# A change to a kernel

A Trainium2 kernel in raw Bass. Each change is traced through the code before it is run; then its result is given, and at the end why.

## The inputs

From the reference program:

~~~python
D_MODEL = 1024
BATCH = 1
SEQ = 256
DEPTH = 2
CHUNK = 64
N_MIXERS = 4
Q_BLOCK = 128
EPS = 1e-6
GMLP_CHUNK = 128
GMLP_WIDTH = 1024
GMLP_GROUPS = 8
GMLP_GROUP_DIM = GMLP_WIDTH // GMLP_GROUPS
DIFF_HEADS = 8
DIFF_HEAD_DIM = 64
DIFF_V_DIM = 2 * DIFF_HEAD_DIM
FOX_HEADS = 16
FOX_HEAD_DIM = 64
RNN_WIDTH = 1280
RNN_BLOCKS = 16
RNN_BLOCK_DIM = RNN_WIDTH // RNN_BLOCKS
RNN_CONV = 4
RGLRU_C = 8.0
D_FF = 2816
FFN_CONV = 3
REL_BUCKETS = 32
REL_MAX_DIST = 128
N_A = (DEPTH - 0 + N_MIXERS - 1) // N_MIXERS
N_B = (DEPTH - 1 + N_MIXERS - 1) // N_MIXERS
N_C = (DEPTH - 2 + N_MIXERS - 1) // N_MIXERS
N_D = (DEPTH - 3 + N_MIXERS - 1) // N_MIXERS
DEPTH_2 = 1
D_MIX = D_MODEL
MLA_HEADS = 8
MLA_NOPE = 64
MLA_ROPE = 32
MLA_V = 64
MLA_Q_RANK = 384
MLA_KV_RANK = 256
ROPE_BASE = 10000.0
MOBA_HEADS = 8
MOBA_HEAD_DIM = 64
MOBA_BLOCK = 256
MOBA_TOPK = 3
FFN_RES = 0.5
NEG_INF = -1e30
D_IN = sum(IN_SPLITS)
D_CAT = MLA_HEADS * MLA_V + MOBA_HEADS * MOBA_HEAD_DIM
def setup_inputs(seed=0):
    out = dict(first_inputs(seed))
    for name, value in second_inputs(seed + 1).items():
        if name != "x":
            out[name + "_2"] = value
    return out
def setup_inputs(seed=0):
    import zlib
    import numpy as np
    out = dict(_drawn_inputs(seed))
    spreads = {}
    factors = {'ffn_conv_b': 4.255,
     'ffn1_norm_2': 8.0,
     'mix_norm_2': 8.0,
     'mla_q_norm_2': 8.0,
     'mla_kv_norm_2': 8.0,
     'ffn2_norm_2': 23.134,
     'final_norm_2': 7.412}
    for name, (base, spread) in spreads.items():
        noise = np.random.default_rng([zlib.crc32(name.encode()), seed]).standard_normal(out[name].shape)
        drawn = base * np.exp(spread * noise) if base else spread * noise
        out[name] = __import__('jax').numpy.asarray(drawn.astype(out[name].dtype))
    for name, factor in factors.items():
        out[name] = (out[name] * factor).astype(out[name].dtype)
    return out
~~~

## The kernel

This version passes the check below. Parts that the changes do not touch are left out, as marked.

~~~python
import math
from contextlib import ExitStack
import concourse.bass as bass
from concourse import mybir
F32 = mybir.dt.float32
F32R = mybir.dt.float32r
I32 = mybir.dt.int32
ALU = mybir.AluOpType
ACT = mybir.ActivationFunctionType
AX_X = mybir.AxisListType.X
P = 128
T = 256
TT = T // P
D = 1024
KT = D // P
FF = 2816
NF = FF // P
W = 1024
RING = 6
EPS = 1e-6
# ... lines 21 to 27 stand in the diff
LAMBDA_INIT = 0.8 - 0.6 * math.exp(-0.3 * 1)
REL = 384
# ... lines 30 to 32 left out
DIFF = FFN0 + 3 * NF
FFN1 = DIFF + 4 * KT
FFN2 = FFN1 + 3 * NF
MIX = FFN2 + 3 * NF
# ... lines 37 to 49 left out
K_ID, K_PERM, K_MASK, K_INV = 0, P, 2 * P, 2 * P + SC
N_CST = K_INV + 1
PRE_G = [C_NORM, C_NORM + 2 * KT, C_NORM + 4 * KT, C_NORM + 6 * KT,
# ... lines 53 to 61 left out
def build_program(nc, io):
    with ExitStack() as ctx:
        def sb(name, shape, dt=F32):
            return ctx.enter_context(nc.sbuf_tensor(name, shape, dt))
        def ps(name, shape):
            return ctx.enter_context(nc.psum_tensor(name, shape, F32))
        def sem(name):
            return ctx.enter_context(nc.semaphore(name))
# ... lines 70 to 75 left out
        AH = sb("a_high", [P, KT, T], F32R)
        AL = sb("a_low", [P, KT, T], F32R)
        c4h = sb("c4_high", [P, T], F32R)
        c4l = sb("c4_low", [P, T], F32R)
        sq = sb("sq", [P, KT, T])
        big1 = sb("big1", [P, 2048])
        big2 = sb("big2", [P, 2048])
        big3 = sb("big3", [P, 2048])
        wa = sb("wa", [P, 2, 2, SC])
        wb = sb("wb", [P, 2, 2, SC])
        wc = sb("wc", [P, 2, 2, SC])
        qk = sb("qk", [P, 2, 2, T])
# ... lines 88 to 94 stand in the diff
        ones = sb("ones", [P, P])
        rbc = sb("rbc", [P, T])
        rt = sb("rt", [P, TT])
        diag = sb("diag", [P, 4, P])
# ... lines 99 to 105 stand in the diff
        lnr = sb("lnr", [P, TT])
        nm, sm, rs = (sb(n, [P, 2, 4]) for n in ("nm", "sm", "rs"))
        lamc = sb("lamc", [P, 2])
        ss = sb("ss", [P, TT, HEADS])
        ssd = sb("ssd", [P, TT, HEADS])
        ssr = sb("ssr", [P, TT, HEADS])
        lamrow = sb("lamrow", [P, 4, DIFF_D])
        lams = sb("lams", [P, 4])
        subg = sb("subg", [P, 1])
# ... lines 115 to 117 left out
        G = ps("G", [P, 2, 512])
        Y = ps("Y", [P, KT, T])
        Z = ps("Z", [P, 512])
        PB = ps("PB", [P, 512])
        Yb = Y[:].rearrange("p (b j) t -> p b (j t)", b=4)
        ident = cst[:, K_ID:K_ID + P]
        vg = big1[:].rearrange("p (t c) -> p t c", t=TT)
        u8 = big2[:].rearrange("p (k t) -> p k t", k=KT)
        wsT = big3[:, 0:D]
        off = big3[:, D:2 * D].rearrange("p (g t) -> p g t", g=KT)
        bsrow = wc[:].rearrange("p a b c -> p (a b c)")[:, 0:D]
        otok = big2[:].rearrange("p (t e d) -> p t e d", t=TT, e=HEADS)
        mobaV = big1[:, 0:1024].rearrange("p (t c) -> p t c", t=TT)
        mlaV = big1[:, 1024:2048].rearrange("p (t c) -> p t c", t=TT)
        qT = big2[:].rearrange("p (e t) -> p e t", e=HEADS)
        kT = big3[:].rearrange("p (e t) -> p e t", e=HEADS)
# ... lines 134 to 142 stand in the diff
        CH = [AH[:, k, :] for k in range(4)] + [c4h[:]]
        CL = [AL[:, k, :] for k in range(4)] + [c4l[:]]
        ld = [sem(f"landed{s}") for s in range(RING)]
        hi = sem("high_split")
        lo = sem("low_split")
        used = sem("panels_used")
        x_in = [sem(f"x_in{k}") for k in range(4)]
        par_in, cst_in, ws_in, rel_in, pos_in, lam_in, out_sem = (
            sem(n) for n in ("par_in", "cst_in", "ws_in", "rel_in", "pos_in", "lam_in", "out_stored"))
        consts = sem("consts_set")
        ws_masked, rowsum_r, off_r = sem("ws_masked"), sem("rowsum_r"), sem("off_r")
        relt_ps, relt_r, rel_wr, rel_rd, bias_r = (
            sem(n) for n in ("relt_ps", "relt_r", "rel_written", "rel_read", "bias_r"))
        pos_r, ang_r, sin_r, tab_r, dist_r = (sem(n) for n in ("pos_r", "ang_r", "sin_r", "tables_r", "dist_r"))
# ... lines 157 to 162 left out
        xr, cv0, cva, cv, ac_r, pr, hh, hl = (
            sem(n) for n in ("ffn_in", "tap2", "tap1", "conv_r", "gated", "product", "hid_high", "hid_low"))
        vg_r, mv_s, lnsd_r, vhat_r, ug_r, u_r, m_r, vp_r, s_r = (
            sem(n) for n in ("vg_r", "mean_var", "lnsd_r", "vhat_r", "ug_r", "u_r", "mixed_r", "vp_r", "s_r"))
        ah, al = sem("a_high_r"), sem("a_low_r")
        v_r, qk_r, sc_r, nm_r, ex_r, at_r, T_r, pt_r, pv_r, ov_r, ss_r, ot_r = (
            sem(n) for n in ("v_r", "qk_r", "scores_r", "negmax_r", "exp_r", "attn_r", "turned", "turned_r",
                             "pv_r", "ov_r", "ss_r", "out_turned"))
# ... lines 171 to 178 stand in the diff
        scratch_ap = scratch.ap()
        block = ctx.enter_context(nc.Block())
        def linker(eng, s):
            n = [0]
            def link(ins):
                n[0] += 1
# ... lines 185 to 191 stand in the diff
        @block.sync
        def _(sp):
            panels = io["panels"]
            def load(n, j):
                sp.dma_start(raw[:, j, :], panels[n]).then_inc(ld[j], 16)
# ... lines 197 to 204 stand in the diff
                    sp.wait_ge(lo, i * RING + (j + 1 - RING))
                    load(i * RING + j, j)
            for n in range(turns * RING, PANELS):
                sp.wait_ge(lo, n + 1 - RING)
# ... lines 209 to 214 left out
        def _(pool):
            link = linker(pool, pc)
# ... lines 217 to 241 left out
            for bits in (6, 15, 24, None):
                part = rest if bits is None else math.floor(rest * 2.0 ** bits) / 2.0 ** bits
# ... lines 244 to 247 left out
            for q, c0, n in ((0, 0, P), (1, P, T)):
# ... lines 249 to 253 left out
                link(g.tensor_scalar(tmp[:, 0:n], d, 0.0, 2.0, ALU.max, ALU.mult))
                link(g.tensor_tensor(d, tmp[:, 0:n], d, ALU.subtract))
            g.tensor_tensor(dist[:], dist[:], cst[:, K_MASK:K_MASK + SC], ALU.subtract).then_inc(dist_r, 1)
# ... lines 257 to 264 stand in the diff
                    g.tensor_tensor(h[:, j, :], h[:, j, :], u8[:, j, :], ALU.add).then_inc(h_r, 1)
            for b in POST:
# ... lines 267 to 279 stand in the diff
            def split(n, j, turn):
                act.wait_ge(ld[j], turn * 16 + 16)
                s.copy(WH[:, j, :], raw[:, j, :]).then_inc(hi, 1)
            def splits(first, last):
                for n in range(first, last + 1):
                    if n >= RING:
                        act.wait_ge(used, n - RING + 1)
                    split(n, n % RING, n // RING)
            loads = [-1]
            def preload(func):
                loads[0] += 1
                s.activation(junk[:, loads[0]:loads[0] + 1], eps[:], func)
            def stat(b, post):
                k = stat_at(b, post)
                act.wait_ge(st_ms, k + 1)
                s.activation(rbc[:], PB[:, 0:T], ACT.Sqrt, bias=eps[:], scale=1.0 / D).then_inc(st_std, 1)
# ... lines 296 to 374 left out
            def exps(a):
                b = a % 2
                act.wait_ge(nm_r, a + 1)
                if a >= 2:
                    act.wait_ge(at_r, a - 1)
                for m in range(2):
                    s.activation(wb[:, b, m, 0:P], wa[:, b, m, 0:P], ACT.Exp, bias=nm[:, b, m:m + 1],
                                 accum_out=sm[:, b, m:m + 1])
                    last = s.activation(wb[:, b, m, P:SC], wa[:, b, m, P:SC], ACT.Exp, bias=nm[:, b, 2 + m:3 + m],
                                        accum_out=sm[:, b, 2 + m:3 + m])
                last.then_inc(ex_r, 1)
            def turned_out(a, m):
                act.wait_ge(T_r, seen_turns(a, m) + 1)
# ... lines 388 to 395 stand in the diff
                          io["lam"].to_broadcast([P, 4 * DIFF_D])).then_inc(lam_in, 16)
# ... lines 397 to 402 left out
            act.wait_ge(used, 2 * 4)
            for t in range(TT):
                for c in range(2):
                    s.activation(vg[:, t, c * 512:(c + 1) * 512], Yb[:, 2 * c + t, :],
                                 ACT.Gelu_apprx_tanh, scale=rt[:, t:t + 1]).then_inc(vg_r, 1)
            splits(12, 13)
# ... lines 409 to 426 stand in the diff
            preload(ACT.Exp)
            s.activation(lams[:, 2:4], lams[:, 0:2], ACT.Exp).then_inc(lam_e, 1)
# ... lines 429 to 432 left out
            act.wait_ge(used, DIFF + 8)
            for c in range(2):
# ... lines 435 to 460 stand in the diff
            ffn(2, FFN2, False)
# ... lines 462 to 479 left out
            act.wait_ge(used, B + 10)
            for t in range(TT):
                s.activation(mobaV[:, t, :], Yb[:, t, :], ACT.Copy, scale=rt[:, t:t + 1]).then_inc(v_r, 1)
            splits(B + 15, B + 18)
# ... lines 484 to 525 stand in the diff
            ffn(3, FFN3, False)
            boundary(7)
        @block.vector
        def _(dve):
            v = nc.vector
            link = linker(dve, dv)
            def split(j):
                v.tensor_tensor(WL[:, j, :], raw[:, j, :], WH[:, j, :].bitcast(F32), ALU.subtract).then_inc(lo, 1)
            def splits(first, last):
                for n in range(first, last + 1):
                    dve.wait_ge(hi, n + 1)
                    split(n % RING)
            def stat(b, post):
                k = stat_at(b, post)
                dve.wait_ge(st_std, k + 1)
                v.reciprocal(rbc[:], rbc[:]).then_inc(st_bc, 1)
                dve.wait_ge(st_bc, k + 1)
# ... lines 543 to 585 left out
            def spread(ap, n):
                return ap.unsqueeze(1).to_broadcast([ap.shape[0], n, ap.shape[1]])
# ... lines 588 to 641 left out
            def evac_qk(a, n_used, scale):
                g = a % 2 if a < HEADS else (a - 7) % 2
                dve.wait_ge(used, n_used)
                v.scalar_tensor_tensor(out=qk[:, a % 2, 0, :], in0=G[:, g, 0:T], scalar=scale, in1=rbc[:],
                                       op0=ALU.mult, op1=ALU.mult)
                v.tensor_tensor(qk[:, a % 2, 1, :], G[:, g, T:2 * T], rbc[:], ALU.mult).then_inc(qk_r, 1)
# ... lines 648 to 654 stand in the diff
                elif a < 12:
# ... lines 656 to 664 left out
            def weigh(a):
# ... lines 666 to 715 left out
            def u_pair(k):
                dve.wait_ge(used, 10 + 2 * k)
                if k >= 2:
# ... lines 719 to 728 stand in the diff
                    out=sq[:, k, :].rearrange("p (n t) -> p n t", n=2),
                    in0=Y[:, k, :].rearrange("p (n t) -> p n t", n=2),
# ... lines 731 to 754 stand in the diff
            v.tensor_scalar(subg[:], par[:, C_SUB:C_SUB + 1], 1.0 - LAMBDA_INIT, None, ALU.mult)
            ffn(0, FFN0, True)
            dve.wait_ge(lam_e, 1)
            v.scalar_tensor_tensor(out=lams[:, 0:1], in0=lams[:, 3:4], scalar=-LAMBDA_INIT, in1=lams[:, 2:3],
                                   op0=ALU.add, op1=ALU.subtract).then_inc(lam_r, 1)
# ... lines 760 to 797 stand in the diff
            ffn(2, FFN2, False)
# ... lines 799 to 801 left out
            for k in range(3):
                dve.wait_ge(used, B + 2 * k + 2)
# ... lines 804 to 819 left out
            for t in range(4):
                last = v.tensor_scalar(diag[:, t, :], ident, rtc[:, t:t + 1], None, ALU.mult)
            last.then_inc(cdiag, 1)
# ... lines 823 to 835 stand in the diff
            evac_qk(8, B + 12, DIFF_D ** -0.5)
# ... lines 837 to 842 left out
            def outs(a):
# ... lines 844 to 850 left out
                last.then_inc(ov_r, 1)
            def low_out(a):
# ... lines 853 to 870 stand in the diff
                                G[0:64, (11 + u) % 2, :].rearrange("p (m t) -> p m t", m=2),
                                spread(rkv[0:64, :], 2), ALU.mult).then_inc(mk_r, 1)
# ... lines 873 to 876 left out
            weigh(9)
# ... lines 878 to 920 stand in the diff
            ffn(3, FFN3, False)
            boundary(7)
        @block.tensor
        def _(pe):
            mm = nc.tensor.matmul
            def ready(n):
                pe.wait_ge(hi, n + 1)
                pe.wait_ge(lo, n + 1)
            def product(out, j, c, w, xh, xl, first, last, skip=False):
                mm(out, WH[:, j, c:c + w], xh, start=first, stop=False, skip_group_check=skip)
                mm(out, WH[:, j, c:c + w], xl, start=False, stop=False, skip_group_check=skip)
                return mm(out, WL[:, j, c:c + w], xh, start=False, stop=last, skip_group_check=skip)
            def tile_out(n, j, out):
                ready(n)
                for k in range(KT):
                    last = product(out, j, k * P, P, XH[:, k, :], XL[:, k, :], k == 0, k == KT - 1)
                last.then_inc(used, 1)
# ... lines 938 to 943 left out
            def stat(b):
                pe.wait_ge(h_acc, b + 1)
                add_up(0, True, True)
# ... lines 947 to 961 left out
            def rows_step(n, k0, outs, b=None):
                ready(n)
                j = n % RING
                for k2 in range(2):
# ... lines 966 to 969 left out
                    for t in range(TT):
                        xh, xl = XH[:, k, t * P:(t + 1) * P], XL[:, k, t * P:(t + 1) * P]
                        mm(outs[t], xh, hic, start=k == 0, stop=False)
# ... lines 973 to 986 stand in the diff
                    end = product(Y[:, k, :], j, k * P, P, xh, xl, first and k % 2 == 0, last, skip=True)
                    if last and k in (1, 3, 5):
                        end.then_inc(y_bank, 1)
                end.then_inc(used, 1)
# ... lines 991 to 1025 left out
            def scores(a):
                b = a % 2
                if a < 12:
                    pe.wait_ge(qk_r, a + 1)
                for m in range(2):
                    if a < 12:
# ... lines 1032 to 1039 stand in the diff
            def turn(a, m):
                if a < HEADS:
                    pe.wait_ge(at_r, a + 1)
                else:
                    pe.wait_ge(ex_r, a + 1)
                if seen_turns(a, m):
                    pe.wait_ge(pt_r, seen_turns(a, m))
                if a >= 10 and m == 0:
                    pe.wait_ge(al, HEADS + (12 if a == 12 else a - 1))
                src = wc[:, a % 2, 0, :] if a < HEADS else wb[:, a % 2, m, :]
                for c in range(3):
                    last = nc.tensor.transpose(PB[:, c * P:(c + 1) * P], src[:, c * P:(c + 1) * P], ident)
                last.then_inc(T_r, 1)
            def weigh_values(a, m):
# ... lines 1054 to 1064 left out
                if a < HEADS or m == 1:
                    last.then_inc(pv_r, 1)
            pe.wait_ge(consts, 1)
            pe.wait_ge(rel_in, 16)
            mm(Z[0:HEADS, 0:REL], relw[:, 0:HEADS], relw[:, HEADS:HEADS + REL], start=True, stop=True)\
# ... lines 1070 to 1080 stand in the diff
                if k >= 4 and k % 2 == 0:
                    pe.wait_ge(ug_r, k // 2 - 1)
# ... lines 1083 to 1093 left out
            for k in range(KT):
                pe.wait_ge(al, k + 1)
                n = GMLP + 16 + k
                rows_into_y(n, n % RING, AH[:, k, :], AL[:, k, :], k == 0, k == KT - 1)
            post(1)
            ffn(0, FFN0, 1)
# ... lines 1100 to 1138 stand in the diff
            ffn(2, FFN2, 4)
            B = MIX
# ... lines 1141 to 1166 left out
            def moba_pair(j):
                if j == 0:
                    pe.wait_ge(cu_r, 3)
                elif j == 1:
                    pe.wait_ge(kr_r, 1)
                elif j >= 2:
                    pe.wait_ge(qk_r, HEADS + j - 1)
                for m in range(2):
                    n = B + 10 + 2 * j + m
                    tile_out(n, n % RING, G[:, (j + 1) % 2, m * T:(m + 1) * T])
# ... lines 1177 to 1207 stand in the diff
                if u % 2 == 0:
                    ready(n)
# ... lines 1210 to 1215 left out
            def mla_v():
# ... lines 1217 to 1228 left out
            def pair_out(a):
                pe.wait_ge(ov_r, a + 1)
                if a in (11, 15):
                    pe.wait_ge(al, HEADS + a)
                else:
                    pe.wait_ge(pt_r, seen_turns(a + 1, 1) + 1)
                for t in range(TT):
                    last = nc.tensor.transpose(PB[:, t * P:(t + 1) * P], otk[:, a % 2, t, :], ident)
                last.then_inc(ot_r, 1)
# ... lines 1238 to 1244 left out
            scores(8)
            moba_pair(2)
# ... lines 1247 to 1261 stand in the diff
                    pe.wait_ge(nm_r, a + 1)
                    scores(a + 1)
# ... lines 1264 to 1290 left out
def _mix_panels(w_in, w_uq, w_ukv, w_out):
    import numpy as np
    c = _feature_panels(w_in[:, 0:Q_RANK + KV_RANK])
    kr = _feature_panels(np.tile(w_in[:, 640:672], (1, 4)))
# ... lines 1295 to 1305 stand in the diff
    return np.concatenate([c, kr, mv, pairs, uq, uk, uv, rows[4:], rows[:4]])
def _cols(v):
# ... lines 1308 to 1315 left out
def _consts():
    import numpy as np
    c = np.zeros((P, N_CST), np.float32)
    c[:, K_ID:K_ID + P] = np.eye(P)
# ... lines 1320 to 1331 stand in the diff
    import concourse.bacc as _bacc
    from concourse.bass_utils import run_bass_kernel_spmd as _run
# ... lines 1334 to 1367 left out
    io = {k[3:]: nc.dram_tensor(k, v.shape, mybir.dt.from_np(v.dtype), kind="ExternalInput").ap()
          for k, v in arrays.items()}
# ... lines 1370 to 1374 left out
~~~

## The check

Each version is built for the chip and then run in the instruction-level simulator with its race detector on. The run must end, and the outputs must be finite and agree with the reference within bounds. A version can fail by a data race, a semaphore race, a deadlock, NaN or inf, wrong values, a read of memory that it has not written, or a refusal by the build. The simulator fills memory that was never written with NaN and refuses most reads of bytes that still belong to an earlier tile.

## Change 1, to the kernel above

~~~diff
--- before.py
+++ after.py
@@ -21,7 +21,7 @@
 NEG = -1.0e30
 HEADS = 8
 DIFF_D = 64
-QD = 96
+QD, RD = 96, 32
 ROT = 64
 Q_RANK, KV_RANK = 384, 256
 SC = P + T
@@ -88,7 +88,7 @@
         otk = sb("otk", [P, 2, TT, P])
         bias = sb("bias", [P, HEADS, SC])
         dist = sb("dist", [P, SC])
-        cosk, sink, cosq, sinq = (sb(n, [P, T]) for n in ("cosk", "sink", "cosq", "sinq"))
+        cosk, sink, facq = (sb(n, [P, T]) for n in ("cosk", "sink", "facq"))
         krt, rot = sb("krt", [P, T]), sb("rot", [P, T])
         par = sb("par", [P, N_PAR])
         cst = sb("cst", [P, N_CST])
@@ -99,7 +99,7 @@
         rtc = sb("rtc", [P, 4])
         stdc = sb("stdc", [P, 4])
         eps = sb("eps", [P, 1])
-        junk = sb("junk", [P, 24])
+        junk = sb("junk", [P, 32])
         lnst = sb("lnst", [P, TT, 2, 6])
         lnmv = sb("lnmv", [P, TT, 2])
         lnsd = sb("lnsd", [P, TT])
@@ -134,9 +134,7 @@
         craw = wa[:].rearrange("p a b c -> p (a b c)")[:, 0:5 * T].rearrange("p (k t) -> p k t", k=5)
         csq = wb[:].rearrange("p a b c -> p (a b c)")[:, 0:5 * T].rearrange("p (k t) -> p k t", k=5)
         sqb = sq[:].rearrange("p (b j) t -> p b (j t)", b=4)
-        qrot = sq[:, 0:2, :].rearrange("p e t -> p (e t)")
-        qraw = sq[:, 2:4, :].rearrange("p e t -> p (e t)")
-        CR, SR, rkv = sq[:, 4, :], sq[:, 5, :], sq[:, 6, :]
+        CR, rkv = sq[:, 4, :], sq[:, 6, :]
         relw = otk[:].rearrange("p a b c -> p (a b c)")[0:32, 0:HEADS + REL]
         lamp = otk[:, 1, :, 0:DIFF_D]
         relt = qk[:].rearrange("p a b c -> p (a b c)")[0:HEADS, 0:REL]
@@ -171,8 +169,7 @@
         ssd_r, on_r = sem("ssd_r"), sem("on_r")
         cu_r, csq_r, cms, cstd, cdiag, cbc, ch_r, cl_r, kr_ps, kr_r = (
             sem(n) for n in ("cu_r", "csq_r", "cms", "cstd", "cdiag", "cbc", "ch_r", "cl_r", "kr_ps", "kr_r"))
-        kt_rot, qu_ps, qraw_r, qt_r, qp_r, q2_r, mq_r, mk_r, mlav_r = (
-            sem(n) for n in ("kt_rot", "qu_ps", "qraw_r", "qt_r", "qp_r", "q2_r", "mq_r", "mk_r", "mlav_r"))
+        kt_rot, qu_ps, qt_r, mk_r, mlav_r = (sem(n) for n in ("kt_rot", "qu_ps", "qt_r", "mk_r", "mlav_r"))
         ku_ps = sem("ku_ps")
         dv, pc, ac = sem("vector_chain"), sem("pool_chain"), sem("scalar_chain")
         scratch = nc.dram_tensor("rel_rows", [HEADS, P * REL], F32)
@@ -185,7 +182,7 @@
                 ins.then_inc(s, 1)
                 eng.wait_ge(s, n[0])
             return link
-        Q_DONE = [(qu_ps, 1), (qu_ps, 2), (used, MIX + 20), (used, MIX + 21)]
+        Q_DONE = [(qu_ps, 1), (qu_ps, 2), (qu_ps, 3), (used, MIX + 21)]
         K_DONE = [(ku_ps, 1), (used, MIX + 22), (ku_ps, 2), (used, MIX + 23)]
         def seen_turns(a, m):
             return a if a < HEADS else HEADS + 2 * (a - HEADS) + m
@@ -197,8 +194,11 @@
             sp.dma_start(par[:], io["params"]).then_inc(par_in, 16)
             for k in range(4):
                 sp.dma_start(h[:, 2 * k:2 * k + 2, :], io["x"][:, 2 * k:2 * k + 2, :]).then_inc(x_in[k], 16)
-            for n in range(RING):
-                load(n, n)
+                if k < 3:
+                    load(2 * k, 2 * k)
+                    load(2 * k + 1, 2 * k + 1)
+            sp.dma_start(wsT, io["w_s"]).then_inc(ws_in, 16)
+            sp.dma_start(bsrow, io["b_s"].to_broadcast([P, D])).then_inc(ws_in, 16)
             turns = PANELS // RING
             with sp.Fori(1, turns) as i:
                 for j in range(RING):
@@ -257,8 +257,9 @@
             pool.wait_ge(sin_r, 1)
             link(g.tensor_tensor(cosk[:], cosk[:], cosk[:], ALU.mult))
             link(g.tensor_scalar(cosk[:], cosk[:], -2.0, 1.0, ALU.mult, ALU.add))
-            g.tensor_scalar(cosq[:], cosk[:], QD ** -0.5, None, ALU.mult)
-            g.tensor_scalar(sinq[:], sink[:], QD ** -0.5, None, ALU.mult).then_inc(tab_r, 1)
+            link(g.tensor_scalar(facq[0:QD, :], cosk[0:QD, :], QD ** -0.5, None, ALU.mult))
+            g.tensor_scalar(facq[QD:P, :], sink[QD:P, :], QD ** -0.5, None, ALU.mult).then_inc(tab_r, 1)
+            pool.wait_ge(tab_r, 1)
             def add_branch(b):
                 for j in range(KT):
                     pool.wait_ge(t_r, KT * (b - 1) + j + 1)
@@ -267,13 +268,8 @@
                 add_branch(b)
             pool.wait_ge(h_r, KT * len(POST))
             pool.wait_ge(kr_r, 1)
-            g.tensor_copy(kT[ROT:QD, :, :], krt[ROT:QD, :].unsqueeze(1).to_broadcast([QD - ROT, HEADS, T]))\
+            g.tensor_copy(kT[ROT:P, :, :], krt[ROT:P, :].unsqueeze(1).to_broadcast([P - ROT, HEADS, T]))\
                 .then_inc(kt_rot, 1)
-            for u in range(4):
-                pool.wait_ge(q2_r, u + 1)
-                dst = qT[ROT:QD, 2 * u:2 * u + 2, :]
-                g.tensor_tensor(dst, dst, qrot[ROT:QD, :].rearrange("p (e t) -> p e t", e=2), ALU.add)\
-                    .then_inc(mq_r, 1)
         @block.scalar
         def _(act):
             s = nc.scalar
@@ -388,8 +384,6 @@
                 s.copy(wc[:, a % 2, 1 if a < HEADS else m, :], PB[:, 0:SC]).then_inc(pt_r, 1)
             act.dma_start(relw, io["rel"]).then_inc(rel_in, 16)
             act.dma_start(cst[:], io["consts"]).then_inc(cst_in, 16)
-            act.dma_start(wsT, io["w_s"]).then_inc(ws_in, 16)
-            act.dma_start(bsrow, io["b_s"].to_broadcast([P, D])).then_inc(ws_in, 16)
             act.dma_start(posi[:, 0:T], io["pos_row"].to_broadcast([P, T])).then_inc(pos_in, 16)
             act.dma_start(posi[:, T:T + TT], io["pos_col"]).then_inc(pos_in, 16)
             act.dma_start(lamrow[:].rearrange("p a b -> p (a b)"),
@@ -409,18 +403,28 @@
             act.wait_ge(mv_s, 1)
             s.activation(lnsd[:], lnmv[:, :, 1], ACT.Sqrt, bias=eps[:]).then_inc(lnsd_r, 1)
             preload(ACT.Gelu_apprx_tanh)
-            for k in range(4):
+            def gate_u(k):
                 act.wait_ge(ug_r, k + 1)
                 s.activation(u8[:, 2 * k:2 * k + 2, :], wa[:, k % 2, :, 0:T], ACT.Gelu_apprx_tanh).then_inc(u_r, 1)
-                splits(14 + 2 * k, 15 + 2 * k)
+            def high_s(k):
+                act.wait_ge(s_r, k + 1)
+                s.copy(AH[:, k, :], sq[:, k, :]).then_inc(ah, 1)
+            gate_u(0)
+            splits(14, 15)
+            gate_u(1)
+            splits(16, 17)
+            for k in range(4):
+                high_s(k)
+            gate_u(2)
+            splits(18, 19)
+            high_s(4), high_s(5)
+            gate_u(3)
+            high_s(6), high_s(7)
+            splits(20, 22)
             act.wait_ge(ang_r, 1)
             s.activation(sink[:], posf[:, 0, 0:T], ACT.Sin)
             s.activation(cosk[:], posf[:, 0, 0:T], ACT.Sin, scale=0.5).then_inc(sin_r, 1)
-            for k in range(KT):
-                act.wait_ge(s_r, k + 1)
-                s.copy(AH[:, k, :], sq[:, k, :]).then_inc(ah, 1)
-                if k >= 1:
-                    splits(21 + k, 21 + k)
+            splits(23, 28)
             boundary(1)
             ffn(0, FFN0, True)
             act.wait_ge(lam_s, 1)
@@ -435,26 +439,45 @@
                 for t in range(TT):
                     s.activation(vg[:, t, c * 512:(c + 1) * 512], Yb[:, 2 * c + t, :],
                                  ACT.Copy, scale=rt[:, t:t + 1]).then_inc(v_r, 1)
-            for k in range(HEADS + 2):
-                if k < HEADS:
-                    splits(DIFF + 13 + 2 * k, DIFF + 14 + 2 * k)
+            def squares_out(e):
+                act.wait_ge(ov_r, e + 1)
+                for t in range(TT):
+                    last = s.activation(sq[:, t, 0:P], otok[:, t, e, :], ACT.Square, accum_out=ss[:, t, e:e + 1])
+                return last
+            def rms_out(first, end, n):
+                preload(ACT.Sqrt)
+                act.wait_ge(ac, n)
+                s.activation(ssd[:, :, first:end], ss[:, :, first:end], ACT.Sqrt, bias=eps[:], scale=1.0 / P)\
+                    .then_inc(ssd_r, 1)
+            def high_head(e):
+                act.wait_ge(ot_r, e + 1)
+                s.activation(AH[:, e, :], G[:, e % 2, 0:T], ACT.Copy, scale=subg[:]).then_inc(ah, 1)
+            for k in range(HEADS):
+                splits(DIFF + 13 + 2 * k, DIFF + 14 + 2 * k)
                 if k >= 2:
                     turned_out(k - 2, 0)
-                if 1 <= k <= HEADS:
+                if k == HEADS - 1:
+                    rms_out(0, 5, 1)
+                    preload(ACT.Exp)
+                if k >= 1:
                     exps(k - 1)
                 if k >= 2:
-                    act.wait_ge(ov_r, k - 1)
-                    for t in range(TT):
-                        last = s.activation(sq[:, t, 0:P], otok[:, t, k - 2, :], ACT.Square,
-                                            accum_out=ss[:, t, k - 2:k - 1])
-                    if k == HEADS + 1:
+                    last = squares_out(k - 2)
+                    if k == 6:
                         last.then_inc(ac, 1)
-            act.wait_ge(ac, 1)
-            s.activation(ssd[:], ss[:], ACT.Sqrt, bias=eps[:], scale=1.0 / P).then_inc(ssd_r, 1)
-            for e in range(HEADS):
-                act.wait_ge(ot_r, e + 1)
-                s.activation(AH[:, e, :], (PB, Z)[e % 2][:, 0:T], ACT.Copy, scale=subg[:]).then_inc(ah, 1)
-                splits(DIFF + 29 + e, DIFF + 29 + e)
+            exps(7)
+            turned_out(6, 0)
+            high_head(0), high_head(1)
+            turned_out(7, 0)
+            squares_out(6)
+            splits(DIFF + 29, DIFF + 29)
+            high_head(2)
+            squares_out(7).then_inc(ac, 1)
+            rms_out(5, HEADS, 2)
+            for e in range(3, HEADS):
+                high_head(e)
+                splits(DIFF + 27 + e, DIFF + 27 + e)
+            splits(DIFF + 35, DIFF + 36)
             boundary(3)
             ffn(1, FFN1, True)
             boundary(4)
@@ -484,42 +507,35 @@
             def cast(a):
                 act.wait_ge(ot_r, a + 1)
                 s.copy(AH[:, a - 4 if a < 12 else a - 12, :], PB[:, 0:T]).then_inc(ah, 1)
-            def raw_q(u):
-                act.wait_ge(*Q_DONE[u])
-                if u >= 1:
-                    act.wait_ge(qp_r, u)
-                s.copy(qraw[0:QD, :], G[0:QD, (7 + u) % 2, :]).then_inc(qraw_r, 1)
             exps(8)
             turned_out(8, 0), turned_out(8, 1)
             splits(B + 19, B + 21)
             exps(9)
             turned_out(9, 0), turned_out(9, 1)
+            cast(8)
             splits(B + 22, B + 23)
-            exps(10), cast(8), raw_q(0)
+            exps(10)
             turned_out(10, 0), turned_out(10, 1)
-            exps(11), cast(9)
+            cast(9)
+            exps(11)
             splits(B + 24, B + 24)
-            turned_out(11, 0)
-            raw_q(1)
-            turned_out(11, 1)
+            turned_out(11, 0), turned_out(11, 1)
             cast(10)
-            raw_q(2)
-            splits(B + 25, B + 25)
-            raw_q(3)
+            splits(B + 25, B + 26)
             cast(11)
-            splits(B + 26, B + 28)
+            exps(12)
+            splits(B + 27, B + 28)
             act.wait_ge(used, B + 24)
             for t in range(TT):
                 s.activation(mlaV[:, t, :], G[:, 1 - t, :], ACT.Copy, scale=rtc[:, 2 + t:3 + t]).then_inc(mlav_r, 1)
             splits(B + 29, B + 29)
-            exps(12)
             for a in range(12, 16):
                 turned_out(a, 0), turned_out(a, 1)
-                if a < 15:
-                    exps(a + 1)
                 if a > 12:
                     cast(a - 1)
                 splits(B + 18 + a, B + 18 + a)
+                if a < 15:
+                    exps(a + 1)
             cast(15)
             splits(B + 34, B + 36)
             boundary(6)
@@ -648,7 +664,7 @@
             def combine(a):
                 b = a % 2
                 dve.wait_ge(sc_r, a + 1)
-                src = (G[:] if a >= 12 else Yb[:, 2 * b:2 * b + 2, :])[:, :, 0:SC]
+                src = (G[:] if a > 12 else Yb[:, 2 * b:2 * b + 2, :])[:, :, 0:SC]
                 out = wa[:, b, :, :]
                 if a < HEADS:
                     link(v.tensor_tensor(out, src, spread(bias[:, a, :], 2), ALU.add))
@@ -719,10 +735,15 @@
                     dve.wait_ge(u_r, k - 1)
                 v.tensor_tensor(wa[:, k % 2, :, 0:T], G[:, k % 2, :].rearrange("p (m t) -> p m t", m=2),
                                 spread(rbc[:], 2), ALU.mult).then_inc(ug_r, 1)
+            def gate(k):
+                dve.wait_ge(u_r, k // 2 + 1)
+                v.tensor_tensor(sq[:, k, :], sq[:, k, :], u8[:, k, :], ALU.mult).then_inc(s_r, 1)
+            def a_low(k):
+                dve.wait_ge(ah, k + 1)
+                v.tensor_tensor(AL[:, k, :], sq[:, k, :], AH[:, k, :].bitcast(F32), ALU.subtract).then_inc(al, 1)
             u_pair(0)
             splits(14, 15)
             u_pair(1)
-            splits(16, 17)
             for k in range(KT):
                 dve.wait_ge(m_r, k // 2 + 1)
                 last = v.scalar_tensor_tensor(
@@ -731,24 +752,22 @@
                     scalar=par[:, C_LNG + k:C_LNG + k + 1], in1=spread(off[:, k, :], 2),
                     op0=ALU.mult, op1=ALU.add)
             last.then_inc(vp_r, 1)
+            splits(16, 17)
             dve.wait_ge(vp_r, 1)
+            for k in range(4):
+                gate(k)
             u_pair(2)
+            for k in range(4):
+                a_low(k)
             splits(18, 19)
+            gate(4), gate(5)
             u_pair(3)
-            splits(20, 21)
+            a_low(4), a_low(5)
+            gate(6), gate(7)
+            a_low(6), a_low(7)
+            splits(20, 22)
             dve.wait_ge(lam_in, 16)
-            def a_low(k):
-                dve.wait_ge(ah, k + 1)
-                v.tensor_tensor(AL[:, k, :], sq[:, k, :], AH[:, k, :].bitcast(F32), ALU.subtract).then_inc(al, 1)
-            for k in range(KT):
-                dve.wait_ge(u_r, k // 2 + 1)
-                v.tensor_tensor(sq[:, k, :], sq[:, k, :], u8[:, k, :], ALU.mult).then_inc(s_r, 1)
-                if k >= 1:
-                    a_low(k - 1)
-                if k >= 2:
-                    splits(20 + k, 20 + k)
-            a_low(KT - 1)
-            splits(28, 28)
+            splits(23, 28)
             boundary(1)
             link(v.tensor_tensor(lamp, lamrow[:, 0:4:2, :], lamrow[:, 1:4:2, :], ALU.mult))
             v.tensor_reduce(lams[:, 0:2], lamp, AX_X, ALU.add).then_inc(lam_s, 1)
@@ -760,38 +779,56 @@
             boundary(2)
             splits(DIFF + 8, DIFF + 12)
             dve.wait_ge(bias_r, 1)
-            for k in range(HEADS + 2):
-                if k < HEADS:
-                    evac_qk(k, DIFF + 10 + 2 * k, DIFF_D ** -0.5)
-                    splits(DIFF + 13 + 2 * k, DIFF + 13 + 2 * k)
-                if 1 <= k <= HEADS:
+            def head_values(e):
+                dve.wait_ge(pv_r, e + 1)
+                for t in range(TT):
+                    last = v.tensor_scalar(otok[:, t, e, :], Z[:, T + t * P:T + (t + 1) * P],
+                                           rs[:, e % 2, 2 * t:2 * t + 1], None, ALU.mult)
+                last.then_inc(ov_r, 1)
+            def inverse_rms(first, end, n):
+                dve.wait_ge(ssd_r, n)
+                link(v.reciprocal(ssr[:, :, first:end], ssd[:, :, first:end]))
+            def norm_head(e):
+                for t in range(TT):
+                    last = v.tensor_scalar(otok[:, t, e, :], otok[:, t, e, :], ssr[:, t, e:e + 1], None, ALU.mult)
+                last.then_inc(on_r, 1)
+            def low_head(e):
+                dve.wait_ge(ah, HEADS + e + 1)
+                v.scalar_tensor_tensor(out=AL[:, e, :], in0=G[:, e % 2, 0:T], scalar=subg[:],
+                                       in1=AH[:, e, :].bitcast(F32), op0=ALU.mult, op1=ALU.subtract).then_inc(al, 1)
+            for k in range(HEADS):
+                evac_qk(k, DIFF + 10 + 2 * k, DIFF_D ** -0.5)
+                splits(DIFF + 13 + 2 * k, DIFF + 13 + 2 * k)
+                if k >= 1:
                     combine(k - 1)
-                if k < HEADS:
-                    splits(DIFF + 14 + 2 * k, DIFF + 14 + 2 * k)
+                splits(DIFF + 14 + 2 * k, DIFF + 14 + 2 * k)
                 if k >= 2:
-                    dve.wait_ge(pv_r, k - 1)
-                    for t in range(TT):
-                        last = v.tensor_scalar(otok[:, t, k - 2, :], Z[:, T + t * P:T + (t + 1) * P],
-                                               rs[:, k % 2, 2 * t:2 * t + 1], None, ALU.mult)
-                    last.then_inc(ov_r, 1)
-                if 1 <= k <= HEADS:
+                    head_values(k - 2)
+                if k == HEADS - 1:
+                    combine(7)
+                    inverse_rms(0, 5, 1)
+                    norm_head(0)
+                if k >= 1:
                     weigh(k - 1)
-            dve.wait_ge(ssd_r, 1)
-            link(v.reciprocal(ssr[:], ssd[:]))
-            for k in range(HEADS + 1):
-                if k < HEADS:
-                    for t in range(TT):
-                        last = v.tensor_scalar(otok[:, t, k, :], otok[:, t, k, :], ssr[:, t, k:k + 1], None, ALU.mult)
-                    last.then_inc(on_r, 1)
-                if k >= 1:
-                    e = k - 1
-                    dve.wait_ge(ah, HEADS + k)
-                    v.scalar_tensor_tensor(out=AL[:, e, :], in0=(PB, Z)[e % 2][:, 0:T], scalar=subg[:],
-                                           in1=AH[:, e, :].bitcast(F32), op0=ALU.mult, op1=ALU.subtract)\
-                        .then_inc(al, 1)
-                    if k >= 2:
-                        splits(DIFF + 27 + k, DIFF + 27 + k)
-            splits(DIFF + 36, DIFF + 36)
+            norm_head(1)
+            weigh(7)
+            low_head(0), low_head(1)
+            head_values(6)
+            norm_head(2)
+            splits(DIFF + 29, DIFF + 29)
+            head_values(7)
+            norm_head(3)
+            low_head(2)
+            norm_head(4)
+            inverse_rms(5, HEADS, 2)
+            for e in range(3, HEADS):
+                if e < HEADS - 2:
+                    norm_head(e + 2)
+                low_head(e)
+                if e == HEADS - 3:
+                    norm_head(HEADS - 1)
+                splits(DIFF + 27 + e, DIFF + 27 + e)
+            splits(DIFF + 35, DIFF + 36)
             boundary(3)
             ffn(1, FFN1, True)
             boundary(4)
@@ -823,13 +860,12 @@
             splits(B + 12, B + 12)
             dve.wait_ge(tab_r, 1)
             dve.wait_ge(kr_ps, 1)
-            v.tensor_tensor(rot[ROT:QD, :], G[ROT:QD, 0, 0:T], sink[ROT:QD, :], ALU.mult)
-            link(v.tensor_tensor(krt[ROT:QD, :], krt[ROT:QD, :], cosk[ROT:QD, :], ALU.mult))
-            v.tensor_tensor(krt[ROT:QD, :], krt[ROT:QD, :], rot[ROT:QD, :], ALU.add).then_inc(kr_r, 1)
+            v.tensor_tensor(rot[ROT:P, :], G[ROT:P, 0, 0:T], sink[ROT:P, :], ALU.mult)
+            link(v.tensor_tensor(krt[ROT:P, :], krt[ROT:P, :], cosk[ROT:P, :], ALU.mult))
+            v.tensor_tensor(krt[ROT:P, :], krt[ROT:P, :], rot[ROT:P, :], ALU.add).then_inc(kr_r, 1)
             splits(B + 13, B + 13)
             dve.wait_ge(cbc, 1)
-            v.tensor_tensor(CR[0:QD, :], cosq[0:QD, :], PB[0:QD, 0:T], ALU.mult)
-            v.tensor_tensor(SR[ROT:QD, :], sinq[ROT:QD, :], PB[ROT:QD, 0:T], ALU.mult)
+            v.tensor_tensor(CR, facq[:], PB[:, 0:T], ALU.mult)
             link(v.tensor_copy(rkv[0:64, :], PB[0:64, T:2 * T]))
             splits(B + 14, B + 15)
             dve.wait_ge(dist_r, 1)
@@ -853,18 +889,10 @@
                 dve.wait_ge(ah, HEADS + a + 1)
                 k = a - 4 if a < 12 else a - 12
                 v.tensor_tensor(AL[:, k, :], PB[:, 0:T], AH[:, k, :].bitcast(F32), ALU.subtract).then_inc(al, 1)
-            def q_plain(u):
-                dve.wait_ge(qraw_r, u + 1)
-                v.tensor_tensor(qT[0:QD, 2 * u:2 * u + 2, :],
-                                G[0:QD, (7 + u) % 2, :].rearrange("p (m t) -> p m t", m=2),
-                                spread(CR[0:QD, :], 2), ALU.mult).then_inc(qt_r, 1)
-            def q_turned(u):
-                dve.wait_ge(qp_r, u + 1)
-                if u >= 1:
-                    dve.wait_ge(mq_r, u)
-                v.tensor_tensor(qrot[ROT:QD, :].rearrange("p (m t) -> p m t", m=2),
-                                G[ROT:QD, (7 + u) % 2, :].rearrange("p (m t) -> p m t", m=2),
-                                spread(SR[ROT:QD, :], 2), ALU.mult).then_inc(q2_r, 1)
+            def queries(u):
+                dve.wait_ge(*Q_DONE[u])
+                v.tensor_tensor(qT[:, 2 * u:2 * u + 2, :], G[:, (7 + u) % 2, :].rearrange("p (m t) -> p m t", m=2),
+                                spread(CR, 2), ALU.mult).then_inc(qt_r, 1)
             def keys(u):
                 dve.wait_ge(*K_DONE[u])
                 v.tensor_tensor(kT[0:64, 2 * u:2 * u + 2, :],
@@ -878,43 +906,39 @@
             combine(10)
             low_out(8)
             splits(B + 22, B + 23)
-            q_plain(0)
+            queries(0)
             outs(9)
             weigh(10)
             combine(11)
             low_out(9)
-            q_plain(1)
+            queries(1)
             splits(B + 24, B + 24)
             outs(10)
             weigh(11)
-            q_turned(0)
+            queries(2)
             low_out(10)
-            q_plain(2)
             splits(B + 25, B + 25)
+            queries(3)
             outs(11)
-            q_turned(1)
-            q_plain(3)
-            q_turned(2)
+            keys(0)
+            splits(B + 26, B + 26)
             low_out(11)
-            splits(B + 26, B + 26)
-            keys(0)
-            q_turned(3)
             keys(1)
+            combine(12)
+            keys(2)
             splits(B + 27, B + 27)
-            keys(2)
+            weigh(12)
             keys(3)
             splits(B + 28, B + 29)
-            combine(12)
-            weigh(12)
             for a in range(12, 16):
                 if a < 15:
                     combine(a + 1)
                 if a > 12:
                     low_out(a - 1)
+                splits(B + 18 + a, B + 18 + a)
                 outs(a)
                 if a < 15:
                     weigh(a + 1)
-                splits(B + 18 + a, B + 18 + a)
             low_out(15)
             splits(B + 34, B + 36)
             boundary(6)
@@ -973,14 +997,21 @@
                         mm(outs[t], xh, loc, start=False, stop=False)
                         last = mm(outs[t], xl, hic, start=False, stop=k == KT - 1)
                 last.then_inc(used, 1)
+            def row_sums():
+                pe.wait_ge(ws_masked, 1)
+                for c in range(2):
+                    last = mm(G[:, c, :], ones[:], wsT[:, c * 512:(c + 1) * 512], start=True, stop=True)
+                last.then_inc(rowsum_r, 1)
             def all_rows(n, b):
                 for q in range(4):
                     for c in range(2):
                         if b in POST and q == 0:
                             pe.wait_ge(t_r, KT * (b - 1) + 4 * c + 4)
                         rows_step(n + 2 * q + c, 2 * q, [Yb[:, 2 * c + t, :] for t in range(TT)], b)
-                    if q == 2 and b > 0:
+                    if q == 2:
                         stat(b)
+                        if b == 0:
+                            row_sums()
             def rows_into_y(n, j, xh, xl, first, last):
                 ready(n)
                 for k in range(KT):
@@ -1032,8 +1063,8 @@
                         out = Yb[:, 2 * b + m, :]
                         q, k = qk[64 * m:64 * m + 64, b, 0, :], qk[64 * m:64 * m + 64, b, 1, :]
                     else:
-                        out = G[:, m, :]
-                        q, k = qT[0:QD, 2 * (a - 12) + m, :], kT[0:QD, 2 * (a - 12) + m, :]
+                        out = Yb[:, m, :] if a == 12 else G[:, m, :]
+                        q, k = qT[:, 2 * (a - 12) + m, :], kT[:, 2 * (a - 12) + m, :]
                     mm(out[:, 0:P], q[:, 0:P], k[:, 0:P], start=True, stop=True)
                     last = mm(out[:, P:SC], q[:, P:T], k[:, :], start=True, stop=True)
                 last.then_inc(sc_r, 1)
@@ -1070,11 +1101,6 @@
                 .then_inc(relt_ps, 1)
             pe.wait_ge(relt_r, 1)
             all_rows(GMLP, 0)
-            pe.wait_ge(ws_masked, 1)
-            for c in range(2):
-                last = mm(G[:, c, :], ones[:], wsT[:, c * 512:(c + 1) * 512], start=True, stop=True)
-            last.then_inc(rowsum_r, 1)
-            stat(0)
             token_rms(0)
             pe.wait_ge(off_r, 1)
             for k in range(KT):
@@ -1100,39 +1126,42 @@
             post(2)
             all_rows(DIFF, 2)
             token_rms(2)
-            for k in range(HEADS + 2):
-                if k < HEADS:
-                    if k >= 2:
-                        pe.wait_ge(qk_r, k - 1)
-                    for m in range(2):
-                        n = DIFF + 8 + 2 * k + m
-                        tile_out(n, n % RING, G[:, k % 2, m * T:(m + 1) * T])
+            for k in range(HEADS):
+                if k >= 2:
+                    pe.wait_ge(qk_r, k - 1)
+                for m in range(2):
+                    n = DIFF + 8 + 2 * k + m
+                    tile_out(n, n % RING, G[:, k % 2, m * T:(m + 1) * T])
                 if k >= 2:
                     turn(k - 2, 0)
                 if k == 1:
                     pe.wait_ge(v_r, 4)
-                if 1 <= k <= HEADS:
+                if k >= 1:
                     scores(k - 1)
                 if k >= 2:
                     weigh_values(k - 2, 0)
             def head_out(e):
                 pe.wait_ge(on_r, e + 1)
-                if e >= 2:
-                    pe.wait_ge(al, HEADS + e - 1)
-                else:
-                    pe.wait_ge(pt_r, HEADS)
+                pe.wait_ge(al, HEADS + e - 1) if e >= 2 else pe.wait_ge(qk_r, HEADS)
                 for t in range(TT):
-                    last = nc.tensor.transpose((PB, Z)[e % 2][:, t * P:(t + 1) * P],
-                                               otok[:, t, e, :], ident)
+                    last = nc.tensor.transpose(G[:, e % 2, t * P:(t + 1) * P], otok[:, t, e, :], ident)
                 last.then_inc(ot_r, 1)
-            head_out(0)
-            head_out(1)
-            for k in range(KT):
-                pe.wait_ge(al, HEADS + k + 1)
-                n = DIFF + 24 + k
-                rows_into_y(n, n % RING, AH[:, k, :], AL[:, k, :], k == 0, k == KT - 1)
-                if k + 2 < HEADS:
-                    head_out(k + 2)
+            def head_rows(e):
+                pe.wait_ge(al, HEADS + e + 1)
+                n = DIFF + 24 + e
+                rows_into_y(n, n % RING, AH[:, e, :], AL[:, e, :], e == 0, e == KT - 1)
+            scores(7)
+            turn(6, 0)
+            head_out(0), head_out(1)
+            weigh_values(6, 0)
+            turn(7, 0)
+            pe.wait_ge(nm_r, HEADS)
+            head_rows(0)
+            weigh_values(7, 0)
+            for e in range(1, HEADS):
+                if e + 1 < HEADS:
+                    head_out(e + 1)
+                head_rows(e)
             post(3)
             ffn(1, FFN1, 3)
             post(4)
@@ -1177,31 +1206,25 @@
             def mla_q(u):
                 if u == 0:
                     pe.wait_ge(cl_r, 5)
-                    pe.wait_ge(qk_r, 11)
-                elif u == 1:
-                    pe.wait_ge(qk_r, 12)
+                if u < 2:
+                    pe.wait_ge(qk_r, 11 + u)
                 else:
-                    pe.wait_ge(q2_r, u - 1)
+                    pe.wait_ge(qt_r, u - 1)
                 for m in range(2):
-                    e = 2 * u + m
-                    n = B + 18 + e // 3
-                    if e % 3 == 0:
-                        ready(n)
                     for k in range(3):
-                        last = product(G[0:QD, (7 + u) % 2, m * T:(m + 1) * T], n % RING, (e % 3 * 3 + k) * QD, QD,
+                        blk = 3 * (2 * u + m) + k
+                        n = B + 18 + blk // 8
+                        if blk % 8 == 0:
+                            ready(n)
+                        last = product(G[:, (7 + u) % 2, m * T:(m + 1) * T], n % RING, blk % 8 * P, P,
                                        CH[k], CL[k], k == 0, k == 2)
-                    if e % 3 == 2 or e == HEADS - 1:
-                        last.then_inc(used, 1)
-                    elif m == 1:
-                        last.then_inc(qu_ps, 1)
-            def mla_turn(u):
-                pe.wait_ge(qraw_r, u + 1)
-                pe.wait_ge(qt_r, u + 1)
-                mm(G[0:QD, (7 + u) % 2, :], cst[0:QD, K_PERM:K_PERM + QD], qraw[0:QD, :],
-                   start=True, stop=True).then_inc(qp_r, 1)
+                        if blk % 8 == 7:
+                            last.then_inc(used, 1)
+                if u < 3:
+                    last.then_inc(qu_ps, 1)
             def mla_k(u):
                 if u < 2:
-                    pe.wait_ge(q2_r, u + 3)
+                    pe.wait_ge(qt_r, u + 3)
                 else:
                     pe.wait_ge(mk_r, u - 1)
                 n = B + 21 + u // 2
@@ -1247,15 +1270,15 @@
             turn(8, 0), scores(9), turn(8, 1), weigh_values(8, 0), moba_pair(3), weigh_values(8, 1)
             turn(9, 0), scores(10), turn(9, 1), weigh_values(9, 0), pair_out(8), mla_q(0), weigh_values(9, 1)
             turn(10, 0), scores(11), turn(10, 1), weigh_values(10, 0), pair_out(9), mla_q(1), weigh_values(10, 1)
-            turn(11, 0), mla_turn(0), turn(11, 1), weigh_values(11, 0), pair_out(10), mla_q(2), weigh_values(11, 1)
-            mla_turn(1), mla_q(3), mla_turn(2), pair_out(11), mla_k(0), mla_turn(3)
-            mla_k(1), mla_k(2), mla_k(3), mla_v()
-            pe.wait_ge(mlav_r, 2)
-            pe.wait_ge(mq_r, 4)
+            turn(11, 0), mla_q(2), turn(11, 1), weigh_values(11, 0), pair_out(10), mla_q(3), weigh_values(11, 1)
+            mla_k(0), pair_out(11), mla_k(1)
+            pe.wait_ge(mk_r, 1)
             pe.wait_ge(kt_rot, 1)
             scores(12)
-            pe.wait_ge(nm_r, 12)
+            mla_k(2), mla_k(3), mla_v()
+            pe.wait_ge(nm_r, 13)
             out_rows(0)
+            pe.wait_ge(mlav_r, 2)
             for a in range(12, 16):
                 turn(a, 0)
                 if a < 15:
@@ -1295,11 +1318,9 @@
     mv = _token_panels(w_in[:, 1696:2208])
     mq, mk = _feature_panels(w_in[:, 672:1184]), _feature_panels(w_in[:, 1184:1696])
     pairs = np.stack([mq, mk], axis=1).reshape(8, P, W)
-    uq = np.zeros((3, P, W), w_uq.dtype)
-    heads = w_uq.reshape(3, P, HEADS, QD).transpose(1, 2, 0, 3).reshape(P, HEADS * 3 * QD)
-    for j in range(3):
-        part = heads[:, j * 9 * QD:(j + 1) * 9 * QD]
-        uq[j, :, 0:part.shape[1]] = part
+    heads = w_uq.reshape(3, P, HEADS, QD)
+    heads = np.concatenate([heads, heads[..., ROT + RD // 2:], heads[..., ROT:ROT + RD // 2]], axis=3)
+    uq = heads.transpose(1, 2, 0, 3).reshape(P, 3, W).transpose(1, 0, 2)
     uk = w_ukv.reshape(2, P, 2, 4, P).transpose(2, 1, 3, 0, 4).reshape(2, P, W)
     uv = w_ukv.reshape(2, P, HEADS, 2, 64)[:, :, :, 1].transpose(1, 0, 2, 3).reshape(1, P, W)
     rows = _row_panels(w_out)
@@ -1320,12 +1341,14 @@
     for i in range(16):
         c[ROT + 16 + i, K_PERM + ROT + i] = -1.0
         c[ROT + i, K_PERM + ROT + 16 + i] = 1.0
+        c[QD + 16 + i, K_PERM + QD + i] = 1.0
+        c[QD + i, K_PERM + QD + 16 + i] = 1.0
     q, k = np.arange(T)[:, None], np.arange(T)[None, :]
     mask = np.where(k <= q, 0.0, NEG)
     c[:, K_MASK:K_MASK + P] = mask[0:P, 0:P]
     c[:, K_MASK + P:K_MASK + SC] = mask[P:T]
     inv = np.power(np.float32(10000.0), -np.arange(16, dtype=np.float32) * np.float32(2.0) / np.float32(32))
-    c[ROT:QD, K_INV] = np.tile(inv, 2)
+    c[ROT:P, K_INV] = np.concatenate([inv, inv, -inv, inv])
     return c
 def kernel(**inputs):
     import numpy as np
~~~

### Trace

1. Hunks in order.
   - `RD` is added. `cosq`/`sinq` become `facq` [P,256], `junk` goes to 32 columns, and `qrot`, `qraw`, `SR` and six semaphores go.
   - `Q_DONE[2]` becomes `(qu_ps, 3)`.
   - SP interleaves panel loads with x and takes over the `wsT`/`bsrow` DMAs from ACT.
   - Pool builds `facq`, copies `kT[ROT:P]` and loses its `mq_r` loop.
   - ACT and DVE: the gMLP gate is reordered (`gate_u`, `high_s`, `gate`, `a_low`).
   - ACT and DVE: the differential tail is split into RMS batches 0-4 and 5-7, and heads turn through G instead of PB/Z.
   - ACT and DVE: the MLA query path becomes one multiply, and `combine(12)` reads Y.
   - PE: `row_sums` moves into `all_rows`; new tail order; `mla_q` runs in blocks of 128; `scores(12)` goes to Yb 0-1.
   - Host: `uq`, the permutation and the inverse frequencies gain rows 96-127.

2. Loads. SP issues panels 0..5 exactly once (k=0,1,2 give 2k and 2k+1), so each `ld[j]` still gets 16. `ws_in` still collects two increments of 16. Neither destination changes. Closed.

3. `facq`: rows 0-95 come from `cosk`, rows 96-127 from `sink`, both after `sin_r`. The first write is linked, the second raises `tab_r`, and DVE waits `tab_r` 1 before `CR`. Every row of `CR` is therefore written.

4. Do the rotary signs agree? The host appends x2 then x1 to each head, so query rows 96-111 hold x2 and rows 112-127 hold x1. K_INV there is -inv, then +inv, giving -x2 sin and x1 sin. The key is duplicated: the `kr` panel is tiled four times, so rows 96-127 hold the same 32 values. The new permutation has +1 at `[QD+16+i, QD+i]`, times -sin, giving k1 cos - k2 sin, as in rows 64-79. The dot product over 128 rows equals the rotated one over 96. The kr permutation matmul and the angle reduction are left out.

5. `mla_q`: head 2u+m has blocks 3(2u+m)+k, 0..23, eight to a panel. The pairs end at blocks 5, 11, 17 and 23; `used` rises at 7, 15 and 23. So `qu_ps` 1, 2, 3 and `used` MIX+21 match `Q_DONE`. 8·3·128 = 3072 columns fill three panels of 1024.

6. gMLP. Could DVE block, with `splits(16, 17)` now behind the `m_r` loop? The u tiles use panels 8..15, all split by then. ACT's `gate_u(2)` wants `ug_r` 3, raised after gates 0..3, which want `u_r` 2, given by `gate_u(1)`. `high_s(0..3)` wants `s_r` 4, from the same gates. Row panel 16 waits `al` 1, and `a_low(0)` follows `splits(16, 17)`. `splits(20, 22)` on ACT needs `used` 17, one row panel, available after `al` 1. No cycle.

7. `row_sums` writes G after `stat(0)`, when panels 0..5 are used. Splits up to panel 11 are then free, and panels 6-7 do not need the row sums. Its masking producer is left out, but the wait `ws_masked` stands.

8. Differential tail, waits. At k=7 DVE's `combine(7)` wants `sc_r` 8. PE reaches `scores(7)` after `weigh_values(5, 0)`, which needs ACT's `turned_out(5, 0)`, issued before `rms_out`. `rms_out(0, 5, 1)` wants `ac` 1, raised after `squares_out(4)` at k=6. `weigh(6)` wants `exps(6)`, which ACT issues after `rms_out` and needs only `combine(6)`. `head_out(0)` writes G after `qk_r` 8, so the last query/key evacuation has read it. `head_rows(0)` overwrites Y after `nm_r` 8, behind `combine(7)`. No deadlock shows.

9. Differential tail, DVE list of `norm_head` calls. Before the loop: 0 and 1, then 2, 3, 4, then `inverse_rms(5, HEADS, 2)`. The loop is `for e in range(3, HEADS)` with `if e < HEADS - 2: norm_head(e + 2)`, that is e < 6:
   - e=3: norm_head(5), low_head(3).
   - e=4: norm_head(6), low_head(4).
   - e=5: norm_head(7), low_head(5); then `if e == HEADS - 3: norm_head(HEADS - 1)`, which is norm_head(7) again.
   - e=6, 7: low_head only.

   Head 7 is thus normalised twice. `norm_head` works in place on `otok[:, t, e, :]`, so the second call multiplies by `ssr[:, t, 7]` once more, and `on_r` climbs to 9.

10. Is the second write ordered with PE's read? `head_out(7)` waits `on_r` 8. The sequence 0,1,2,3,4,5,6,7 gives 8 at the first norm_head(7); the repeat gives 9. Its other wait is `al >= HEADS + 7 - 1` = 14, that is 8 from gMLP plus low_head(0..5). low_head(5) precedes the repeat on DVE, so `al` 14 does not cover it either.

11. Does another PE wait cover it? Before `head_out(7)` PE runs `head_rows(5)`, which waits `al` 14 and panel DIFF+29, whose `lo` comes from a split before `head_values(7)`. The first `lo` after the repeat is panel DIFF+32, not needed until the FFN. In the other direction, DVE's repeat waits nothing from PE: low_head(5) waits only `ah` 14, behind `head_out(5)`. So PE's transpose reads `otok[:, t, 7, :]` while DVE's second write to the same bytes is ordered neither before nor after it. The skill overview says engines run in parallel and are ordered only through semaphores.

12. Remaining places. `scores(12)` in Yb 0-1 follows `mk_r` 1, `kt_rot` and the pair work; `combine(12)` selects Yb with b=0 because `a > 12` is false. `out_rows(0)` waits `nm_r` 13, covering that read. The G uses in `mla_k` follow `qt_r` u+3 for u < 2 and `mk_r` u-1 for u = 2 and 3. `pe.wait_ge(mlav_r, 2)` still precedes the first MLA value product. These close.

13. Weighing. The repeated norm_head(7) causes two things. One is an unordered write against a PE read of the same SBUF bytes, present in the semaphore graph on every schedule. The other is a head scaled twice if the write lands first. The race detector would meet the unordered pair during the run, before outputs are compared; wrong values rank second, being dependent on timing. The forecast is a data race on `otok` head 7.

Verdict before the run: it fails with a data race (chance of passing: 4 in 100).

### Result

The version failed with a data race.

~~~text
RaceCondition: Single-core race (core 0)
READ(big2) without proper synchronization with prior op WRITE(big2) which is DVE instruction #507, but this READ is only synchronized with DVE instructions through #501.
Prior Instruction I-2290 : DVE TensorScalarPtr out=[dt.float32@big2_set+896:[[2048, 128], [1, 128]]] in=[dt.float32@big2_set+896:[[2048, 128], [1, 128]], dt.float32@ssr_set+7:[[16, 128], [1, 1]]] op0=AluOpType.mult reverse0=False op1=AluOpType.bypass reverse1=False apply_transpose=False is_tensor_scalar_addr=False is_scalar_tensor_tensor=False is_tensor_tensor_scan=False negate_second_output=False 
Current Instruction I-2294 : DVE TensorScalarPtr out=[dt.float32@big2_set+896:[[2048, 128], [1, 128]]] in=[dt.float32@big2_set+896:[[2048, 128], [1, 128]], dt.float32@ssr_set+7:[[16, 128], [1, 1]]] op0=AluOpType.mult reverse0=False op1=AluOpType.bypass reverse1=False apply_transpose=False is_tensor_scalar_addr=False is_scalar_tensor_tensor=False is_tensor_tensor_scan=False negate_second_output=False 
~~~

## Trying a fix

Step 9 found this: `norm_head(7)` runs twice at e=5. Offset 896 is t=0, head 7; I-2290 is the first call's write, #507, and I-2294 the repeat's read, synchronized only through #501. So DVE races itself before step 11's PE pair. Head 7 needs one call.

~~~diff
--- before.py
+++ after.py
@@ -823,5 +823,5 @@
             inverse_rms(5, HEADS, 2)
             for e in range(3, HEADS):
-                if e < HEADS - 2:
+                if e < HEADS - 3:
                     norm_head(e + 2)
                 low_head(e)
~~~

The loop now calls `norm_head` for 5, 6 and, after `low_head(5)`, 7, so `on_r` ends at 8 as `head_out(7)` wants. Its input from `head_values(7)` is covered by `ssd_r` 2, which follows `ov_r` 8. `low_head(5)` needs only `head_out(5)`, hence `on_r` 6, so no cycle arises. No storage is added. The remaining risk is a fault hidden later, in the reordered MLA part or the left-out lines. Chance of passing: 88 in 100.

The patched version passed the check.

The run confirms that one `norm_head(7)` passes; it was not run on a chip. The guard cures the fault and adds no semaphore. The call now follows `low_head(5)`, which itself waits for nothing that `head_out(7)` gives, and `head_out(7)` waits for its `al` 14 as well. "`low_head(5)` needs only `head_out(5)`" is false: ACT's `splits(DIFF + 31, DIFF + 31)` precedes `high_head(5)` too, with a `used` wait that `head_rows(1)` meets.

## Why change 1 failed

The check wants a wait that covers the write, or an explicit drain, for a read after a write on DVE. Before the change one loop normalised each head once, so no repeat existed. The Trainium skill's VectorE page says same-engine order is no protection, but one intervening DVE op removed the staleness measured, and two stand here. Likely still harmful on a chip (not run): head 7 scaled twice, and PE's `head_out(7)` read unordered with the second write.

The trace in hindsight. Steps 9 to 11 decided it: the duplicate call in step 9 is the root cause. But the pair differs: the trace named PE's transpose read against the repeat's write, while the message reports the repeat's own read against the first write.

Step 1 miscounts: "six semaphores go", but the diff removes four (`qraw_r`, `qp_r`, `q2_r`, `mq_r`); nothing later rests on that count. Step 8 says that `exps(6)` "needs only `combine(6)`", but it also waits for `at_r` 5. The weighing of head 4 comes before it in DVE's order, so the step's conclusion stands. Step 13 is false: "causes two things". There are three; the missed one, DVE's read after its own write, is the one reported. The PE pair of step 11 follows from the waits, but no run shows it; the patched version lacks it and the double scaling, since both came from the repeated call.

Steps 4 and 7 rested in part on left-out lines (angle reduction, masking producer). The patched version's pass settles those for this check.

To carry over. When a software-pipelined loop is rewritten with a guarded call and a tail call, list the calls for every trip: the second run of an in-place step reads what the first wrote, which this check refuses without a wait that covers that write, or an explicit drain, between them, and where the step is a scaling, either would still leave the value scaled twice.
